# A change to a kernel

A Trainium2 kernel in raw Bass for eight cores. Each change is traced through the code before it is run; then its result is given, and at the end why.

## The inputs

From the reference program:

~~~python
D_MODEL = 2048
BATCH = 4
SEQ = 2048
DEPTH = 1
DA_HEADS = 8
DA_HEAD_DIM = 64
D_ATTN = DA_HEADS * 2 * DA_HEAD_DIM
ROPE_THETA = 500000.0
ROT_DIM = DA_HEAD_DIM // 4
Q_BLOCK = 128
D_CONV = 1024
CONV_WIDTH = 31
NORM_EPS = 1e-6
SUBLN_EPS = 1e-5
LN_EPS = 1e-5
SPLITS = (D_ATTN, D_ATTN, D_ATTN, D_ATTN, 2 * D_CONV, D_CONV, D_MODEL, D_MODEL)
D_IN = D_ATTN * 4 + 2 * D_CONV + D_CONV + 2 * D_MODEL
kernel_name = 'hybrid_diffattn_conformer_gated_merge'
def setup_inputs(seed: int = 0) -> dict:
    key = jax.random.key(seed)
    ks = jax.random.split(key, 20)
    f32 = jnp.float32
    L = DEPTH
    def nrm(k, shape, scale):
        return jax.random.normal(k, shape, f32) * scale
    return {
        'x': jax.random.normal(ks[0], (BATCH, SEQ, D_MODEL), f32),
        'norm_pre_w': 1.0 + nrm(ks[1], (L, D_MODEL), 0.01),
        'w_in': nrm(ks[2], (L, D_MODEL, D_IN), D_MODEL ** -0.5),
        'lambda_q1': nrm(ks[3], (L, DA_HEAD_DIM), 0.1),
        'lambda_k1': nrm(ks[4], (L, DA_HEAD_DIM), 0.1),
        'lambda_q2': nrm(ks[5], (L, DA_HEAD_DIM), 0.1),
        'lambda_k2': nrm(ks[6], (L, DA_HEAD_DIM), 0.1),
        'subln_w': 1.0 + nrm(ks[7], (L, 2 * DA_HEAD_DIM), 0.01),
        'w_o_attn': nrm(ks[8], (L, D_ATTN, D_MODEL), D_ATTN ** -0.5),
        'b_glu': nrm(ks[9], (L, 2 * D_CONV), 0.01),
        'w_dw': nrm(ks[10], (L, CONV_WIDTH, D_CONV), CONV_WIDTH ** -0.5),
        'b_dw': nrm(ks[11], (L, D_CONV), 0.01),
        'ln_g': 1.0 + nrm(ks[12], (L, D_CONV), 0.01),
        'ln_b': nrm(ks[13], (L, D_CONV), 0.01),
        'w_pw2': nrm(ks[14], (L, D_CONV, D_MODEL), D_CONV ** -0.5),
        'b_pw2': nrm(ks[15], (L, D_MODEL), 0.01),
        'w_out': nrm(ks[16], (L, D_MODEL, D_MODEL), D_MODEL ** -0.5),
        'norm_post_w': 1.0 + nrm(ks[17], (L, D_MODEL), 0.01),
    }
~~~

## The kernel

This version passes the check below. Parts that the changes do not touch are left out, as marked.

~~~python
import collections
import math
from contextlib import ExitStack
import numpy as np
import ml_dtypes
import concourse.bass as bass
import concourse.mybir as mybir
from concourse.bass_utils import run_bass_kernel_spmd
F32 = mybir.dt.float32
BF16 = mybir.dt.bfloat16
I32 = mybir.dt.int32
AF = mybir.ActivationFunctionType
ALU = mybir.AluOpType
AX = mybir.AxisListType
D = 2048
S = 2048
NB = 4
DIN = 11264
C_Q, C_K, C_V, C_ZA, C_GLU, C_ZC, C_GA, C_GC = 0, 1024, 2048, 3072, 4096, 6144, 7168, 9216
LAM_INIT = 0.8 - 0.6 * math.exp(-0.3 * 0)
ROPE_THETA = 500000.0
CF_BGLU, CF_BDW, CF_LNG, CF_LNB, CF_BPW2, CF_WPRE, CF_SUBLN, CF_N = 0, 16, 24, 32, 40, 56, 72, 200
CW_N = 512
CB_ID, CB_TRI, CB_P32, CB_N = 0, 128, 256, 288
FAMILY = {"glu_v": ("gluT", "gluA", "gluU"), "root_v": ("rs", "dg", "dgx"), "sumsq_v": ("s1", "s2"),
# ... lines 26 to 31 left out
COUNTED_ON = {piece: name for name, pieces in FAMILY.items() for piece in pieces}
class Book:
    def __init__(self, nc, es, sems, known=None):
        self.nc, self.es, self.sems, self.known = nc, es, sems, known
        self.now, self.at = {}, {}
    def sem(self, name):
        if name not in self.sems:
            self.sems[name] = self.es.enter_context(self.nc.semaphore(name))
        return self.sems[name]
    def step(self, name, key, by):
        assert (name,) + key not in self.at, (name, key)
        on = COUNTED_ON.get(name, name)
        self.now[on] = self.now.get(on, 0) + by
        self.at[(name,) + key] = self.now[on]
        return self.sem(on), by
    def done(self, name, *key):
        return self.step(name, key, 1)
    def landed(self, name, *key):
        return self.step(name, key, 16)
    def made(self, name, *key):
        return COUNTED_ON.get(name, name), self.known[(name,) + key] if self.known is not None else 0
class Lane:
    def __init__(self, eng, book):
        self.eng, self.book, self.passed = eng, book, {}
    def wait_ge(self, name, value):
        if value > self.passed.get(name, 0):
            self.passed[name] = value
            self.eng.wait_ge(self.book.sem(name), value)
def panel_cols():
    def rng(c, n=256):
        return list(range(c, c + n))
    def dims(c, j):
        return [c + 64 * hc + 8 * jj + d for jj in (2 * j, 2 * j + 1) for hc in range(16) for d in range(8)]
    p = [rng(C_GLU + 128 * c, 128) + rng(C_GLU + 1024 + 128 * c, 128) for c in range(8)]
    p += [rng(C_ZA + 256 * g) for g in range(4)]
    p += [dims(C_Q, j) for j in range(4)] + [dims(C_K, j) for j in range(4)]
    p += [rng(C_V), rng(C_V + 256), rng(C_ZC), rng(C_V + 512), rng(C_ZC + 256), rng(C_V + 768), rng(C_ZC + 512), rng(C_ZC + 768)]
    for k in range(8):
        p += [rng(C_GA + 256 * k), rng(C_GC + 256 * k)]
    return p
P_GLU, P_ZA, P_Q0, P_Q, P_K0, P_K, P_F = 0, 8, 12, 13, 16, 17, 28
P_V = (20, 21, 23, 25)
P_ZC = (22, 24, 26, 27)
LAST = {0: 2, 1: 2, 2: 3}
ND = 144
class Half:
    def __init__(self, half):
        self.half = half
        if half == 0:
            self.first, self.no, self.halo, self.nx = 0, 1152, 0, 0
            self.xg = ((0, 384), (384, 384), (768, 384))
            self.xtg = ()
            self.fg = ((0, 384), (384, 384), (768, 384))
            self.slots = ((0, 2), (2, 2), (4, 2), (6, 2), (8, 1))
            self.fill = ((('v', 1), ('z', 0, 1)), (('v', 2), ('z', 2)), (('z', 3), ('v', 3), ('z', 4)), (('z', 5, 6, 7),))
        else:
            self.first, self.no, self.halo, self.nx = 1152, 896, 32, 1152
            self.xg = ((0, 288), (288, 320), (608, 320))
            self.xtg = tuple((160 * k, 160) for k in range(7))
            self.fg = ((0, 448), (448, 448))
            self.slots = ((0, 1), (1, 2), (3, 2), (5, 2))
            self.fill = ((('v', 1), ('z', 0)), (('z', 1), ('v', 2)), (('z', 2, 3), ('v', 3)), (('z', 4, 5, 6, 7),))
        self.nh = self.no + self.halo
        self.nu = self.no + 32
        self.nt = self.no // 128
        self.nk = (self.no + self.nx) // 128
        self.kg = [(self.halo + c, n, self.first + c, True) for c, n in self.fg]
        if self.nx:
            self.kg += [(c, 384, c, False) for c in (0, 384, 768)]
    def steps(self):
        out = []
        for si, (q0, nq) in enumerate(self.slots):
            t0 = self.first // 128 + q0
            lst = []
            if nq == 2:
                lst.append([(t0, 0, 256, 0, True), (t0 + 1, 128, 128, 256, True)])
                lst += [[(k, 0, 256, 0, False), (k + 1, 0, 256, 256, False)] for k in range(0, t0, 2)]
            else:
                r = t0 % 4
                ent = [(t0 - r + i, 0, 128, 128 * i, False) for i in range(r)] + [(t0, 0, 128, 128 * r, True)]
                lst.append(ent)
                lst += [[(k + i, 0, 128, 128 * i, False) for i in range(4)] for k in range(0, t0 - r, 4)]
            for n, ent in enumerate(lst):
                out.append((si, q0, nq, ent, n == 0, n == len(lst) - 1))
        return out
class Bump:
    def __init__(self, base, at=0):
        self.base, self.at = base, at
    def bf(self, n):
        v = self.base[:, self.at // 2:self.at // 2 + n]
        self.at += 2 * n
        return v
    def f32(self, n):
        v = self.base[:, self.at // 2:self.at // 2 + 2 * n].bitcast(F32)
        self.at += 4 * n
        return v
    def skip(self, n):
        self.at += n
        return self
def memory(nc, H, ps, mem):
    NO, NH, NU, NX, HALO, NT, NK = H.no, H.nh, H.nu, H.nx, H.halo, H.nt, H.nk
    XM, FM = max(n for _, n in H.xg), max(n for _, n in H.fg)
    NG = len(H.fg)
    KG = H.kg
    half = H.half
    NA = 6
    def sb(name, cols, dt):
        return mem.enter_context(nc.sbuf_tensor("%s%d" % (name, half), [128, cols], dt))[:, :]
    hTo_a = sb("hTo", 16 * NH, BF16)
    hTx_a = sb("hTx", 16 * NX, BF16) if NX else None
    wring = sb("wring", 16384, BF16)
    zoz_a = sb("zoz", NT * 1024, BF16)
    uT_a = sb("uT", 8 * NU, BF16)
    R1 = sb("R1", NH, F32)
    cfs = sb("cfs", CF_N + 2 + 17, F32)
    cbs = sb("cbs", CB_N, BF16)
    small = sb("small", 600, F32)
    nt = small[:, 56:128]
    r1 = sb("r1", 48640 if half == 0 else 38336, BF16)
    hTo = hTo_a.rearrange("p (a n) -> p a n", a=16)
    hTx = hTx_a.rearrange("p (a n) -> p a n", a=16) if NX else None
    uT = uT_a.rearrange("p (c n) -> p c n", c=8)
    zoz = zoz_a.rearrange("p (i n) -> p i n", i=NT)
    ident = cbs[:, CB_ID:CB_ID + 128]
    tri = cbs[:, CB_TRI:CB_TRI + 128]
# ... lines 157 to 176 left out
    ssqh = small[:, 324:396].rearrange("p (h i) -> p h i", h=8)
    rstdh = small[:, 396:468].rearrange("p (h i) -> p h i", h=8)
    onesf = small[:, 468:596]
    ssqp, rstdp = small[:, 324:396], small[:, 396:468]
    ssq4 = small[:, 596:600]
    m = Bump(r1)
    So = m.f32(NH)
    Sx = m.f32(NX) if NX else None
    So_end = m.at
    u4 = m.bf(4 * NU).rearrange("p (j n) -> p j n", j=4)
    wdg = [m.bf(1024).rearrange("p (k n) -> p k n", k=32) for k in range(2)]
    ysq = m.f32(FM)
    md = Bump(r1)
    dgx = [md.f32(128) for k in range(9)] if NX else []
    mq = Bump(r1, So_end)
    xsq = [mq.f32(4 * XM) for k in range(2)]
    m.at = max(m.at, mq.at)
    z_at = m.at
    ta = [m.f32(XM) for k in range(2)]
    tg_b = [m.f32(XM) for k in range(2)]
    mz = Bump(r1, z_at)
    zat = [mz.f32(512) for k in range(2)]
    assert mz.at <= m.at
    dg = [m.f32(128) for k in range(3)]
    rx_at = m.at
    xso = [m.f32(4 * 160).rearrange("p (a n) -> p a n", a=4) for k in range(4)] if NX else []
    Rx = Bump(r1, rx_at).f32(NX) if NX else None
    xs_at = m.at
    s1 = m.f32(NO)
    s2 = m.f32(NO)
    yT = m.f32(8 * NO).rearrange("p (c n) -> p c n", c=8)
    mx = Bump(r1, xs_at)
    xs = [mx.f32(4 * XM) for k in range(7)]
    assert mx.at <= m.at
    cw = m.f32(CW_N)
    w4v = cw[:, 0:256].rearrange("p (c k) -> p c k", c=8)
    lamv = cw[:, 256:512]
    m = Bump(r1, So_end)
    csb = m.f32(2 * FM)
    crs = m.f32(2 * FM)
    rp = [m.f32(2 * FM) for k in range(2)]
    kst = [m.bf(FM) for k in range(4)]
    m = Bump(r1)
    KT = [m.bf(128 * NK) for k in range(2)]
    QT = [m.bf(NO) for k in range(2)]
    VA = [m.bf(NK * 260).rearrange("p (m h e) -> p m h e", m=NK, h=2) for k in range(2)]
    ET = [m.bf(1024).rearrange("p (c n) -> p c n", c=2) for k in range(3)]
# ... lines 224 to 234 left out
    mo = Bump(zoz_a)
    sga, sgc, f1, f2 = (mo.f32(FM) for k in range(4))
    if NX:
        m2 = Bump(hTx_a)
        ozT = m2.bf(8 * NO).rearrange("p (h n) -> p h n", h=8)
        wopb = [m2.bf(4096).rearrange("p (w a n) -> p w a n", w=2, a=8) for k in range(2)]
    else:
        ozT = m.bf(8 * NO).rearrange("p (h n) -> p h n", h=8)
        wopb = [b.bf(4096).rearrange("p (w a n) -> p w a n", w=2, a=8) for b in (m, mo)]
    mi = Bump(zoz_a)
    xs.append(mi.f32(4 * XM))
    xs = [v.rearrange("p (a n) -> p a n", a=4) for v in xs]
    xsq = [v.rearrange("p (a n) -> p a n", a=4) for v in xsq]
    me = Bump(hTo_a)
    xr = [me.f32(D) for k in range(2)]
    ost = [me.f32(D), me.f32(D) if half == 0 else m.f32(D)]
    mu = Bump(uT_a)
    junkG = mu.bf(D)
    wvs = mu.f32(D)
    v = dict(locals())
    names = [k for k in v if k not in ('nc', 'H', 'mem', 'sb', 'm', 'md', 'mq', 'mz', 'mx', 'mo', 'mi', 'me', 'mu', 'm2')]
    return collections.namedtuple('Mem', names)(*[v[k] for k in names])
class Plan:
    def __init__(self, H):
        self.units = []
        self.loaded, self.panel_end = set(), {}
        self.empties = {}
        self.v_event = {}
        self.pairs = [(h,) + st for h in range(8) for st in H.steps()]
        self.takes = self.ropes = self.outs = self.scales = self.vs = 0
        self.subs = {}
        self.order(H)
    def add(self, *unit):
        self.units.append(unit)
    def panel(self, k):
        for n in range(LAST.get(k, k + 3) + 1):
            if n < P_F and n not in self.loaded:
                self.loaded.add(n)
                self.add('w', n, None, self.panel_end.get(n - 4))
    def take(self, ids, event):
        b = ids[self.takes % len(ids)]
        self.takes += 1
        freed = self.empties.get(b)
        self.empties[b] = event
        return b, freed
    def order(self, H):
        add = self.add
        NX, NT, NK, NG, KG = H.nx, H.nt, H.nk, len(H.fg), H.kg
        def own_run(i):
            add('cast', i)
            add('sq', i)
            if i % 4:
                add('sum', i - 1)
            if i % 4 == 3:
                add('sum', i)
        gnum = {}
        def glu(cc, g):
            self.panel(P_GLU + cc)
            gnum[cc, g] = len(gnum)
            add('glu', cc, g, gnum[cc, g])
            if g == 2:
                self.panel_end[cc] = ('gluP', gnum[cc, g], 0)
        def glu_ev(cc, g):
            add('glu_ev', cc, g, gnum[cc, g])
        for i in range(4):
            add('xl', i, None)
        self.loaded.update((0, 1, 2))
        add('w', 0, ('xs1', 1), None)
        add('xl', 4, ('W01', 0))
        for i in range(5, 8):
            add('xl', i, None)
        add('w', 1, ('xs5', 5), None)
        add('w', 2, None, None)
        for i in range(4):
# ... lines 309 to 355 left out
        def oth_run():
            if nx[0] > 0:
                add('xsum', nx[0] - 1)
                if nx[0] + 3 < NP:
                    add('xtl', nx[0] + 3, None)
            if nx[0] < NP:
                add('xcast', nx[0])
            nx[0] += 1
        glu_ev(2, 2)
        nc_ = [0]
        def next_conv():
            c = nc_[0]
            nc_[0] += 1
            add('conv', c)
            if c + 1 < 8:
                add('shift', c + 1)
                add('wd', c + 1)
# ... lines 373 to 401 left out
        def next_epi():
            if epi[0] < 8:
                add('ln', epi[0])
                epi[0] += 1
        def cs_scale(g):
            add('crs', g, self.scales)
            self.scales += 1
        def rope(pk, isq, g):
            self.panel(pk)
            r, o = self.ropes, self.outs
            self.ropes += 1
            self.outs += 2
            t = self.takes
            got = [self.take(all8, ('rp', r, ci)) for ci in range(2)]
            add('rope', pk, isq, g, r, o, t, got)
            self.panel_end[pk] = ('kqP', t + 1)
        def plain(pk, isq, jp, ci, g):
            self.panel(pk)
            o, t = self.outs, self.takes
            self.outs += 1
            b, freed = self.take(all8, ('ko', o))
            add('plain', pk, isq, 2 * jp + ci, ci, g, o, t, b, freed)
            self.panel_end[pk] = ('kqP', t)
# ... lines 425 to 466 left out
            def piece(c, tiles=tiles, box=box):
                if c == 0:
                    box['v'] = self.vs
                    self.vs += 1
                    event = ('vA' if H.half == 0 or self.vs % 2 else 'vD', box['v'])
                    box['b'] = self.take(ids, event)
                    for kt in tiles:
                        self.v_event[g, kt] = event
                    self.panel(P_V[g])
                self.add('v', g, box['v'], tiles, c, box['b'][0], box['b'][1])
                if c == 2 * len(tiles) - 1:
                    self.panel_end[P_V[g]] = ('vP', box['v'])
            out += [lambda c=c, piece=piece: piece(c) for c in range(2 * len(tiles))]
        return out
    def attention(self, H):
        add, pairs = self.add, self.pairs
        NS, NG, NT, NA = len(H.slots), len(H.fg), H.nt, 6
# ... lines 484 to 487 left out
        def spent(e, us):
            now[e] = (max(now['dve'], now['pe']) if e == 'dve' else now['pe']) + us
        def run_first(q):
            _, _, cost, unit = q.pop(0)
            spent('dve', cost)
            add(*unit)
            if unit[0] == 'osc' and unit[2] == NT - 1:
                scaled.add(unit[1])
        def pump():
            while now['dve'] <= now['pe'] + 1.0:
                for q in (urgent, lazy):
                    if q and q[0][1] <= now['pe']:
                        run_first(q)
                        break
                else:
                    return
        def run_zlate(flush=False):
            while zlate:
                unit = zlate.pop(0)
                add(*unit)
                if unit[0] == 'prod':
                    spent('dve', 0.6)
                if not flush:
                    return
        def run_masks():
            while masks:
                add('mask', *masks.pop(0))
                spent('dve', 0.3)
        def qk(n):
            ent = pairs[n][4]
            pb = 2 * (n % 2)
            add('qk', n, (self.empties.get(pb), self.empties.get(pb + 1)))
            self.empties[pb] = self.empties[pb + 1] = ('exp', n)
            spent('pe', sum(x[2] for x in ent) / 1280.0)
            for k, (kt, qo, qn, o, masked) in enumerate(ent):
                if masked:
                    masks.append((n, k, o))
        def pv(n):
            h, si, q0, nq, ent, first, final = pairs[n]
            add('pv', n, [self.empties.get(4 + x) for x in range(nq)] if first else ())
            spent('pe', 0.16 * sum(x[2] // 128 for x in ent))
            if final:
                finalize(n, h, si, q0, nq)
# ... lines 531 to 570 left out
        def turns(h, ids):
            def turn(i0, i1):
                assert h in scaled
                b, freed = self.take(ids, ('tuA' if h % 2 else 'tuD', h, i0))
                add('turn', h, i0, i1, b, freed)
            return [lambda i0=i0: turn(i0, min(i0 + 5, NT)) for i0 in range(0, NT, 5)]
        def zc(cc, g):
            box = {}
            def piece(c):
                if c == 0:
                    box['b'] = self.take(fb, ('zt', cc, g))
                    self.panel(P_ZC[cc // 2])
                add('zc', cc, g, c, box['b'][0], box['b'][1])
                if c == 3:
                    self.panel_end[P_ZC[cc // 2]] = ('zcP', cc, g)
                    run_zlate(True)
                    add('zev', cc, g, box['b'][0])
                    spent('dve', 0.6)
                    zlate.extend((('tanh', cc, g), ('prod', cc, g)))
# ... lines 590 to 635 left out
    def merge_panel(self, n):
        self.add('w', P_F + n, None, self.panel_end[P_F + n - 4])
    def merge(self, H):
        add, NG = self.add, len(H.fg)
# ... lines 640 to 668 left out
        add, NT = self.add, H.nt
# ... lines 670 to 688 left out
def units(n0, n1):
    return [list(range(k, min(k + 2, n1))) for k in range(n0, n1, 2)]
def bank_of(ps):
    def bank(b, n=512, off=0):
        return ps[:, 512 * b + off:512 * b + off + n]
    return bank
def panel_view(M, k):
    slot = k % 4
    return M.wring[:, 4096 * slot:4096 * (slot + 1)].rearrange("p (a n) -> p a n", a=16)
def token_tile(H, M, kt):
    if kt < H.nx // 128:
        return M.hTx[:, :, 128 * kt:128 * kt + 128]
    c = H.halo + 128 * kt - H.nx
    return M.hTo[:, :, c:c + 128]
def group_view(H, M, g):
    c, n, t0, own = H.kg[g]
    if own:
        return M.hTo[:, :, c:c + n], M.R1[:, c:c + n]
    return M.hTx[:, :, c:c + n], M.Rx[:, c:c + n]
def tiles_of(H, g):
    c, n = H.xg[g]
    return [c, c + 128, c + n - 128]
def tensor(eng, H, M, book, plan, ps):
    w, done, made = Lane(eng, book), book.done, book.made
    bank = bank_of(ps)
    NX, NT, NG = H.nx, H.nt, len(H.fg)
    pairs = plan.pairs
    def weights(k, dc):
        w.wait_ge(*made('W%d%d' % (k % 4, dc // 4), k))
    def own_tokens():
        w.wait_ge(*made('castv', 10))
        w.wait_ge(*made('casta', 11))
    def foreign_tokens():
        w.wait_ge(*made('xcastv', 4 * len(H.xtg) - 2))
        w.wait_ge(*made('xcasta', 4 * len(H.xtg) - 1))
        w.wait_ge(*made('halo', 0))
    def projection(pk, ci, g, b, freed, *event):
        wv, (tok, _) = panel_view(M, pk), group_view(H, M, g)
        n = H.kg[g][1]
        (own_tokens if H.kg[g][3] else foreign_tokens)()
        if freed:
            w.wait_ge(*made(*freed))
        for dc in range(16):
            weights(pk, dc)
            mm = eng.matmul(bank(b, n), lhsT=wv[:, dc, 128 * ci:128 * ci + 128], rhs=tok[:, dc, :], start=(dc == 0), stop=(dc == 15))
        mm.then_inc(*done(*event))
    for what, *a in plan.units:
# ... lines 736 to 936 left out
        elif what == 'gmm':
            i, k = a
            IT = 16 * NG
# ... lines 940 to 955 left out
            mm.then_inc(*done('gP', i, k))
def scalar(eng, H, M, book, plan, ps, io):
    w, done, made = Lane(eng, book), book.done, book.made
    bank = bank_of(ps)
    NX, NT, NG, half = H.nx, H.nt, len(H.fg), H.half
    pairs = plan.pairs
    eng.dma_start(out=M.cfs[:, 0:CF_N], in_=io["cf"]).then_inc(*book.landed('cf'))
    eng.dma_start(out=M.cbs, in_=io["cb"]).then_inc(*book.landed('cb'))
    for what, *a in plan.units:
        if what == 'cast':
            i, = a
            g, q = divmod(i, 4)
            c, n = H.xg[g]
            if q % 2:
                w.wait_ge(*made('cf'))
                w.wait_ge(*made('xs%d' % (i % 8), i))
                for k in range(4):
                    cast = eng.activation(out=M.hTo[:, 4 * q + k, c:c + n], in_=M.xs[i % 8][:, k, 0:n], func=AF.Copy,
                                          scale=M.wpre[:, 4 * q + k:4 * q + k + 1])
                cast.then_inc(*done('casta', i))
        elif what == 'sq':
            i, = a
            n = H.xg[i // 4][1]
            w.wait_ge(*made('xs%d' % (i % 8), i))
            if i >= 2:
                w.wait_ge(*made('sum', i - 2, 2 if (i - 2) % 4 else 1))
            eng.activation(out=M.xsq[i % 2][:, :, 0:n], in_=M.xs[i % 8][:, :, 0:n], func=AF.Square).then_inc(*done('sq', i))
        elif what == 'xcast':
            i, = a
            k, q = divmod(i, 4)
            c, n = H.xtg[k]
            xv = M.xso[i % 4]
            w.wait_ge(*made('xso%d' % (i % 4), i))
            if q % 2:
                for k in range(4):
                    cast = eng.activation(out=M.hTx[:, 4 * q + k, c:c + n], in_=xv[:, k, :], func=AF.Copy, scale=M.wpre[:, 4 * q + k:4 * q + k + 1])
                cast.then_inc(*done('xcasta', i))
            w.wait_ge(*made('xcasta' if q % 2 else 'xcastv', i))
            eng.activation(out=xv, in_=xv, func=AF.Square).then_inc(*done('xsq', i))
        elif what == 'fac':
            g, = a
            c0, n = H.xg[g]
            w.wait_ge(*made('fac', g))
            eng.activation(out=M.R1[:, c0:c0 + n], in_=bank(7, n), func=AF.Copy).then_inc(*done('R1', g))
        elif what == 'oth_spread':
            for g in range(3):
                w.wait_ge(*made('spread', g))
                eng.activation(out=M.Rx[:, 384 * g:384 * g + 384], in_=bank(7 - g, 384), func=AF.Copy).then_inc(*done('Rx', g))
        elif what == 'glu_ev':
            cc, g, n = a
# ... lines 1006 to 1023 left out
        elif what == 'za':
            n, g, tiles = a
            w.wait_ge(*made('rs', 'own', 12))
            w.wait_ge(*made('gluU', 23))
            if n >= 2:
# ... lines 1029 to 1033 left out
        elif what == 'stats':
            def banks(b):
                return ps[:, 512 * b:512 * (b + NG)].rearrange("p (g n) -> p g n", g=NG)[:, :, 0:M.FM]
            w.wait_ge(*made('stat', 0, NG - 1))
            eng.activation(out=M.s1.rearrange("p (g n) -> p g n", g=NG), in_=banks(2), func=AF.Copy).then_inc(*done('mu'))
            w.wait_ge(*made('v1'))
            eng.activation(out=M.s2, in_=M.s2, func=AF.Sqrt, bias=M.eps5).then_inc(*done('v2'))
        elif what == 'ln':
            cc, = a
            w.wait_ge(*made('ln', cc, 1))
            eng.activation(out=M.uT[:, cc, 32:H.nu], in_=M.yT[:, cc, :], func=AF.Silu, scale=M.lng[:, cc:cc + 1],
                           bias=M.lnb[:, cc:cc + 1]).then_inc(*done('u2', cc))
        elif what == 'att_begin':
            w.wait_ge(*made('lam', 1, 1))
            eng.activation(out=M.lamt[:, 2:4], in_=M.lamt[:, 0:2], func=AF.Exp).then_inc(*done('lamE'))
            for o in range(plan.outs - 4, plan.outs):
                w.wait_ge(*made('kst%d' % (o % 4), o))
        elif what == 'v':
            g, v, tiles, c, b, freed = a
            if c == 2 * len(tiles) - 1 and (half == 0 or v % 2 == 0):
# ... lines 1054 to 1056 left out
                if g >= 2:
                    w.wait_ge(*made('pv', max(n for n, pr in enumerate(pairs) if pr[0] == 2 * g - 3)))
                for x, kt in enumerate(tiles):
                    ev = eng.activation(out=M.VA[g % 2][:, kt, :, 0:128], in_=bank(b, 256, 256 * x).rearrange("p (h e) -> p h e", h=2),
# ... lines 1061 to 1118 left out
def vector(eng, H, M, book, plan, ps):
    w, done, made = Lane(eng, book), book.done, book.made
    bank = bank_of(ps)
    NX, NT, NG, half, NU = H.nx, H.nt, len(H.fg), H.half, H.nu
    pairs = plan.pairs
    NP = 4 * len(H.xtg)
    def summed(xv, q, sv, name, i):
        eng.tensor_tensor(out=xv[:, 0:2, :], in0=xv[:, 0:2, :], in1=xv[:, 2:4, :], op=ALU.add).then_inc(*done(name, i, 0))
        w.wait_ge(*made(name, i, 0))
        if q == 0:
            eng.tensor_tensor(out=sv, in0=xv[:, 0, :], in1=xv[:, 1, :], op=ALU.add).then_inc(*done(name, i, 1))
        else:
            eng.tensor_tensor(out=sv, in0=sv, in1=xv[:, 0, :], op=ALU.add).then_inc(*done(name, i, 1))
            w.wait_ge(*made(name, i, 1))
            eng.tensor_tensor(out=sv, in0=sv, in1=xv[:, 1, :], op=ALU.add).then_inc(*done(name, i, 2))
# ... lines 1134 to 1159 left out
    for what, *a in plan.units:
        if what == 'cast':
            i, = a
            g, q = divmod(i, 4)
            c, n = H.xg[g]
            if q % 2 == 0:
                w.wait_ge(*made('cf'))
                w.wait_ge(*made('xs%d' % (i % 8), i))
                eng.tensor_tensor(out=M.hTo[:, 4 * q:4 * q + 4, c:c + n], in0=M.xs[i % 8][:, :, 0:n],
                                  in1=M.wpre[:, 4 * q:4 * q + 4].unsqueeze(2).to_broadcast([128, 4, n]), op=ALU.mult).then_inc(*done('castv', i))
        elif what == 'sum':
            i, = a
            g, q = divmod(i, 4)
            c, n = H.xg[g]
            w.wait_ge(*made('sq', i))
            summed(M.xsq[i % 2][:, :, 0:n], q, M.So[:, c:c + n], 'sum', i)
        elif what == 'xcast':
# ... lines 1177 to 1183 left out
        elif what == 'xsum':
            i, = a
            k, q = divmod(i, 4)
            c, n = H.xtg[k]
            w.wait_ge(*made('xsq', i))
            summed(M.xso[i % 4], q, M.Sx[:, c:c + n], 'xsum', i)
        elif what == 'halo0':
# ... lines 1191 to 1258 left out
                    eng.tensor_tensor(out=M.s2[:, hc], in0=M.s2[:, hc], in1=M.ysq[:, 0:n], op=ALU.add).then_inc(*done('s2', m))
# ... lines 1260 to 1272 left out
            def grouped(v):
                return v.rearrange("p (g n) -> p g n", g=NG)
# ... lines 1275 to 1471 left out
def gpsimd(eng, H, M, book, plan, io):
    w, done, made, landed = Lane(eng, book), book.done, book.made, book.landed
    for what, *a in plan.units:
        if what == 'w':
            k, gate, ended = a
            slot = k % 4
            if gate:
                w.wait_ge(*made(*gate))
            if ended:
                w.wait_ge(*made(*ended))
            for c in range(4):
                eng.dma_start(out=M.wring[:, 4096 * slot + 1024 * c:4096 * slot + 1024 * (c + 1)],
                              in_=io["wp"][k, :, 1024 * c:1024 * (c + 1)]).then_inc(*landed('W%d%d' % (slot, c), k))
        elif what == 'wop':
            pi, ended = a
            w.wait_ge(*made(*ended))
            if not H.nx:
                w.wait_ge(*made('u2', 7))
                w.wait_ge(*made('neglam'))
            eng.dma_start(out=M.wopb[pi % 2].rearrange("p w a n -> p (w a n)"), in_=io["wop"][pi]).then_inc(*landed('wop%d' % (pi % 2), pi))
        elif what == 'zev':
            cc, g, b = a
            c0, n = H.fg[g]
            w.wait_ge(*made('u2', cc))
            w.wait_ge(*made('zt', cc, g))
            eng.tensor_tensor(out=M.zw[g % 2][:, 0:n], in0=M.uT[:, cc, 32 + c0:32 + c0 + n], in1=M.zt[g % 2][:, 0:n], op=ALU.mult).then_inc(*done('zw', cc, g))
        elif what == 'woutA':
            q, = a
            w.wait_ge(*made('mT', 0))
            eng.dma_start(out=M.woutA[:, 4 * q:4 * q + 4, :].rearrange("p a n -> p (a n)"), in_=io["wout"][q]).then_inc(*landed('woutA%d' % q))
        elif what == 'woutB':
            q, ended = a
            w.wait_ge(*made(*ended))
            eng.dma_start(out=M.wring[:, 4096 * q:4096 * (q + 1)], in_=io["wout"][4 + q]).then_inc(*landed('woutB%d' % q))
def sync(eng, H, M, book, plan, io):
    w, made, landed = Lane(eng, book), book.made, book.landed
    NX, NT, NG, NU = H.nx, H.nt, len(H.fg), H.nu
    ksw = io["ks"].rearrange("h (c j d) n -> j (h c) d n", c=2, j=8, d=8)
    qsw = io["qs"].rearrange("h (c j d) n -> j (h c) d n", c=2, j=8, d=8)
    def piece(base, c, n, q):
        at = (base + c) * D + 512 * n * q
        return io["xf"][at:at + 512 * n].rearrange("(p a n) -> p a n", p=128, a=4)
    def scratch(isq, j, g, o):
        c, n, t0, own = H.kg[g]
        at = t0 - H.first if isq else t0
        w.wait_ge(*made('ko', o))
        eng.dma_start(out=(qsw if isq else ksw)[j][:, :, at:at + n], in_=M.kst[o % 4][:, 0:n]).then_inc(*landed('kst%d' % (o % 4), o))
    for what, *a in plan.units:
        if what == 'xl':
            i, gate = a
            g, q = divmod(i, 4)
            c, n = H.xg[g]
            if gate:
                w.wait_ge(*made(*gate))
            if i >= 8:
                w.wait_ge(*made('casta' if i % 2 else 'castv', i - 8))
                w.wait_ge(*made('sq', i - 8))
            eng.dma_start(out=M.xs[i % 8][:, :, 0:n], in_=piece(0, c, n, q)).then_inc(*landed('xs%d' % (i % 8), i))
        elif what == 'xtl':
            i, gate = a
            k, q = divmod(i, 4)
            c, n = H.xtg[k]
            if gate:
                w.wait_ge(*made(*gate))
            if i >= 4:
                w.wait_ge(*made('xsum', i - 4, 2 if q else 1))
            eng.dma_start(out=M.xso[i % 4], in_=piece(H.nh, c, n, q)).then_inc(*landed('xso%d' % (i % 4), i))
        elif what == 'cw':
            eng.dma_start(out=M.cw, in_=io["cw"]).then_inc(*landed('cw'))
        elif what == 'glu_ev':
            cc, g, n = a
            if g == 2:
                if H.halo == 0:
                    w.wait_ge(*made('init', 4))
                w.wait_ge(*made('gluU', n))
                eng.dma_start(out=io["usc"][cc, :, 0:NU], in_=M.uT[:, cc, :]).then_inc(*landed('usc%d' % cc))
        elif what == 'shift':
            cc, = a
# ... lines 1550 to 1553 left out
            for i in range(4):
                eng.dma_start(out=M.u4[32 * i:32 * i + 32, :, 0:NU - 3], in_=v[:, :, i:i + NU - 3]).then_inc(*landed('u4', cc, i))
        elif what == 'csl':
            g, c = a
            n = H.kg[g][1]
            w.wait_ge(*made('cv', 8 * NG - 1))
            if c:
                w.wait_ge(*made('crs', c - 1))
            eng.dma_start(out=M.csb[:, 0:2 * n], in_=io["cst"][g, :, 0:2 * n]).then_inc(*landed('csb', c))
        elif what == 'rope':
            pk, isq, g, r, o, t, got = a
            scratch(isq, 0, g, o)
            scratch(isq, 1, g, o + 1)
        elif what == 'plain':
            pk, isq, j, ci, g, o, t, b, freed = a
            scratch(isq, j, g, o)
        elif what == 'load_head':
            h, = a
            if h >= 2:
                w.wait_ge(*made('qk', max(n for n, pr in enumerate(plan.pairs) if pr[0] == h - 2)))
            else:
                for o in range(plan.outs - 4, plan.outs):
                    w.wait_ge(*made('kst%d' % (o % 4), o))
            eng.dma_start(out=M.KT[h % 2], in_=io["ks"][h, :, 0:128 * H.nk]).then_inc(*landed('KT%d' % (h % 2), h))
            eng.dma_start(out=M.QT[h % 2], in_=io["qs"][h, :, 0:H.no]).then_inc(*landed('QT%d' % (h % 2), h))
        elif what == 'wvec':
            w.wait_ge(*made('mP', 16 * NG - 1))
            eng.dma_start(out=M.wvs, in_=io["wvec"]).then_inc(*landed('wvec'))
        elif what == 'gload':
            i, = a
            w.wait_ge(*made('mH', 16 * NG - 1, 1))
            if i >= 2:
                w.wait_ge(*made('g2', i - 2, 1))
            eng.dma_start(out=M.xr[i % 2], in_=io["xr"][128 * i:128 * i + 128, :]).then_inc(*landed('xr%d' % (i % 2), i))
        elif what == 'gout':
            i, = a
            for hh in range(2):
                w.wait_ge(*made('g2', i, hh))
                eng.dma_start(out=io["out"][i * 128:(i + 1) * 128, 1024 * hh:1024 * hh + 1024],
                              in_=M.ost[i % 2][:, 1024 * hh:1024 * hh + 1024]).then_inc(*landed('out%d%d' % (i % 2, hh), i))
        elif what == 'gend':
            i = NT - 1
# ... lines 1596 to 1603 left out
def build_once(counts):
    nc = bass.Bass("TRN2", target_bir_lowering=False)
    def dram(name, shape, dt, kind="ExternalInput"):
        return nc.dram_tensor(name, shape, dt, kind=kind).ap()
    half_d = dram("half", [1, 1], I32)
    io = {"xf": dram("xf", [S * D], F32),
          "xr": dram("xr", [1152, D], F32),
          "wp": dram("wp", [44, 128, 4096], F32),
          "wop": dram("wop", [8, 128, 4096], F32),
          "wout": dram("wout", [8, 128, 4096], F32),
          "cf": dram("cf", [128, CF_N], F32),
# ... lines 1615 to 1618 left out
          "out": dram("out", [1152, D], F32, kind="ExternalOutput"),
          "usc": dram("usc", [8, 128, 1184], BF16, kind="Internal"),
          "ks": dram("ks", [8, 128, S], BF16, kind="Internal"),
          "qs": dram("qs", [8, 128, 1152], BF16, kind="Internal")}
    with ExitStack() as es:
        ps = es.enter_context(nc.psum_tensor("ps", [128, 4096], F32))[:, :]
        sems, sides = {}, []
        for half in range(2):
            with ExitStack() as mem:
                H = Half(half)
                sides.append((H, memory(nc, H, ps, mem), Book(nc, es, sems, counts[half] if counts else None), Plan(H)))
        def both(eng, program):
            half = eng.value_load(half_d[0:1, 0:1])
            with eng.If(half < 1):
                program(sides[0])
            with eng.Else():
                program(sides[1])
        with nc.Block() as block:
            @block.tensor
            def _(eng):
                both(eng, lambda s: tensor(eng, s[0], s[1], s[2], s[3], ps))
            @block.scalar
            def _(eng):
                both(eng, lambda s: scalar(eng, s[0], s[1], s[2], s[3], ps, io))
            @block.vector
            def _(eng):
                both(eng, lambda s: vector(eng, s[0], s[1], s[2], s[3], ps))
            @block.gpsimd
            def _(eng):
                both(eng, lambda s: gpsimd(eng, s[0], s[1], s[2], s[3], io))
            @block.sync
            def _(eng):
                both(eng, lambda s: sync(eng, s[0], s[1], s[2], s[3], io))
    return nc, [s[2].at for s in sides]
def build():
    counts = build_once(None)[1]
    return build_once(counts)[0]
def host_consts(inputs, H):
    cf = np.zeros((128, CF_N), np.float32)
    inv = (ROPE_THETA ** (-np.arange(0, 16, 2, dtype=np.float64) / 16)).astype(np.float32)
    cst = np.zeros((5, 128, 896), np.float32)
    for g, (c, n, t0, own) in enumerate(H.kg):
# ... lines 1661 to 1663 left out
        cst[g, :, 0:2 * n] = np.tile(cs.transpose(2, 0, 1), (16, 1, 1)).reshape(128, 2 * n)
# ... lines 1665 to 1671 left out
    cw = np.zeros((128, CW_N), np.float32)
# ... lines 1673 to 1677 left out
    cb = np.zeros((128, CB_N), np.float32)
    cb[:, CB_ID:CB_ID + 128] = np.eye(128)
    cb[:, CB_TRI:CB_TRI + 128] = np.arange(128)[:, None] <= np.arange(128)[None, :]
    cb[:, CB_P32:CB_P32 + 32] = np.tile(np.eye(32), (4, 1))
    return cf, cw, cb.astype(ml_dtypes.bfloat16), cst
def feature_major(x, groups):
    out = []
    for c, n in groups:
        v = x[c:c + n].reshape(n, 4, 4, 128).transpose(1, 3, 2, 0)
        out.append(np.ascontiguousarray(v).reshape(-1))
    return np.concatenate(out)
def make_in_maps(inputs):
# ... lines 1690 to 1703 left out
    for core in range(8):
        b = core // 2
        H = Half(core % 2)
        lo = H.first - H.halo
        xf = np.zeros(S * D, np.float32)
        own = feature_major(x[b, lo:lo + H.nh], H.xg)
        xf[0:own.size] = own
        if H.nx:
            oth = feature_major(x[b], H.xtg)
            xf[own.size:own.size + oth.size] = oth
        xr = np.zeros((1152, D), np.float32)
        xr[0:H.no] = x[b, H.first:H.first + H.no]
        cf, cw, cb, cst = host_consts(npin, H)
# ... lines 1717 to 1719 left out
def kernel(**inputs):
    nc = build()
    maps = make_in_maps(inputs)
    res = run_bass_kernel_spmd(nc, maps, core_ids=list(range(8)))
    out = np.empty((NB, S, D), np.float32)
    for core in range(8):
        H = Half(core % 2)
        out[core // 2, H.first:H.first + H.no] = np.asarray(res.results[core]["out"], np.float32)[0:H.no]
    return out
~~~

## The check

Each version is built for the chip and then run in the instruction-level simulator with its race detector on. The run must end, and the outputs must be finite and agree with the reference within bounds. A version can fail by a data race, a semaphore race, a deadlock, NaN or inf, wrong values, a read of memory that it has not written, or a refusal by the build. The simulator fills memory that was never written with NaN and refuses most reads of bytes that still belong to an earlier tile.

## Change 1, to the kernel above

~~~diff
--- before.py
+++ after.py
@@ -74,6 +74,7 @@
 P_ZC = (22, 24, 26, 27)
 LAST = {0: 2, 1: 2, 2: 3}
 ND = 144
+X0_N, X0_W = 6, 768
 class Half:
     def __init__(self, half):
         self.half = half
@@ -95,9 +96,18 @@
         self.nu = self.no + 32
         self.nt = self.no // 128
         self.nk = (self.no + self.nx) // 128
+        self.x0 = {}
+        for q in range(4):
+            a, b = 4 * self.xg[0][1] * q, 4 * self.xg[0][1] * (q + 1)
+            if b <= X0_N * X0_W:
+                self.x0[q] = list(range(a // X0_W, -(-b // X0_W)))
         self.kg = [(self.halo + c, n, self.first + c, True) for c, n in self.fg]
         if self.nx:
             self.kg += [(c, 384, c, False) for c in (0, 384, 768)]
+    def came(self, i):
+        if i in self.x0:
+            return [('x0%d' % d, 0) for d in self.x0[i]]
+        return [('xs%d' % (i % 8), i)]
     def steps(self):
         out = []
         for si, (q0, nq) in enumerate(self.slots):
@@ -116,19 +126,21 @@
         return out
 class Bump:
     def __init__(self, base, at=0):
-        self.base, self.at = base, at
+        self.base, self.at = base if isinstance(base, tuple) else (base,), at
     def bf(self, n):
-        v = self.base[:, self.at // 2:self.at // 2 + n]
+        at, base, size = self.at // 2, self.base[0], self.base[0].shape[1]
+        if at + n > size and len(self.base) > 1:
+            at, base = max(at - size, 0), self.base[1]
+            self.at = 2 * (size + at)
         self.at += 2 * n
-        return v
+        assert at + n <= base.shape[1]
+        return base[:, at:at + n]
     def f32(self, n):
-        v = self.base[:, self.at // 2:self.at // 2 + 2 * n].bitcast(F32)
-        self.at += 4 * n
-        return v
+        return self.bf(2 * n).bitcast(F32)
     def skip(self, n):
         self.at += n
         return self
-def memory(nc, H, ps, mem):
+def memory(nc, H, ps, mem, cfs, cbs, r1a):
     NO, NH, NU, NX, HALO, NT, NK = H.no, H.nh, H.nu, H.nx, H.halo, H.nt, H.nk
     XM, FM = max(n for _, n in H.xg), max(n for _, n in H.fg)
     NG = len(H.fg)
@@ -137,17 +149,15 @@
     NA = 6
     def sb(name, cols, dt):
         return mem.enter_context(nc.sbuf_tensor("%s%d" % (name, half), [128, cols], dt))[:, :]
+    r1 = (r1a, sb("rb", 13824 if half == 0 else 3520, BF16))
     hTo_a = sb("hTo", 16 * NH, BF16)
     hTx_a = sb("hTx", 16 * NX, BF16) if NX else None
     wring = sb("wring", 16384, BF16)
     zoz_a = sb("zoz", NT * 1024, BF16)
     uT_a = sb("uT", 8 * NU, BF16)
     R1 = sb("R1", NH, F32)
-    cfs = sb("cfs", CF_N + 2 + 17, F32)
-    cbs = sb("cbs", CB_N, BF16)
     small = sb("small", 600, F32)
     nt = small[:, 56:128]
-    r1 = sb("r1", 48640 if half == 0 else 38336, BF16)
     hTo = hTo_a.rearrange("p (a n) -> p a n", a=16)
     hTx = hTx_a.rearrange("p (a n) -> p a n", a=16) if NX else None
     uT = uT_a.rearrange("p (c n) -> p c n", c=8)
@@ -180,13 +190,23 @@
     ssqp, rstdp = small[:, 324:396], small[:, 396:468]
     ssq4 = small[:, 596:600]
     m = Bump(r1)
+    s1 = m.f32(NO)
+    s2 = m.f32(NO)
+    yT = m.f32(8 * NO).rearrange("p (c n) -> p c n", c=8)
+    x0 = Bump(r1).f32(16 * H.xg[0][1])
+    mx = Bump(r1)
+    xs = [mx.f32(4 * XM) for k in range(7)]
+    assert mx.at <= m.at
+    cw = m.f32(CW_N)
+    w4v = cw[:, 0:256].rearrange("p (c k) -> p c k", c=8)
+    lamv = cw[:, 256:512]
+    So_at = m.at
     So = m.f32(NH)
     Sx = m.f32(NX) if NX else None
     So_end = m.at
     u4 = m.bf(4 * NU).rearrange("p (j n) -> p j n", j=4)
     wdg = [m.bf(1024).rearrange("p (k n) -> p k n", k=32) for k in range(2)]
-    ysq = m.f32(FM)
-    md = Bump(r1)
+    md = Bump(r1, So_at)
     dgx = [md.f32(128) for k in range(9)] if NX else []
     mq = Bump(r1, So_end)
     xsq = [mq.f32(4 * XM) for k in range(2)]
@@ -200,17 +220,8 @@
     dg = [m.f32(128) for k in range(3)]
     rx_at = m.at
     xso = [m.f32(4 * 160).rearrange("p (a n) -> p a n", a=4) for k in range(4)] if NX else []
+    ysq = m.f32(FM)
     Rx = Bump(r1, rx_at).f32(NX) if NX else None
-    xs_at = m.at
-    s1 = m.f32(NO)
-    s2 = m.f32(NO)
-    yT = m.f32(8 * NO).rearrange("p (c n) -> p c n", c=8)
-    mx = Bump(r1, xs_at)
-    xs = [mx.f32(4 * XM) for k in range(7)]
-    assert mx.at <= m.at
-    cw = m.f32(CW_N)
-    w4v = cw[:, 0:256].rearrange("p (c k) -> p c k", c=8)
-    lamv = cw[:, 256:512]
     m = Bump(r1, So_end)
     csb = m.f32(2 * FM)
     crs = m.f32(2 * FM)
@@ -243,7 +254,11 @@
         wopb = [b.bf(4096).rearrange("p (w a n) -> p w a n", w=2, a=8) for b in (m, mo)]
     mi = Bump(zoz_a)
     xs.append(mi.f32(4 * XM))
-    xs = [v.rearrange("p (a n) -> p a n", a=4) for v in xs]
+    def piece(i):
+        n = H.xg[i // 4][1]
+        v = x0[:, 4 * n * i:4 * n * (i + 1)] if i < 4 else xs[i % 8][:, 0:4 * n]
+        return v.rearrange("p (a n) -> p a n", a=4)
+    xp = [piece(i) for i in range(12)]
     xsq = [v.rearrange("p (a n) -> p a n", a=4) for v in xsq]
     me = Bump(hTo_a)
     xr = [me.f32(D) for k in range(2)]
@@ -252,7 +267,7 @@
     junkG = mu.bf(D)
     wvs = mu.f32(D)
     v = dict(locals())
-    names = [k for k in v if k not in ('nc', 'H', 'mem', 'sb', 'm', 'md', 'mq', 'mz', 'mx', 'mo', 'mi', 'me', 'mu', 'm2')]
+    names = [k for k in v if k not in ('nc', 'H', 'mem', 'sb', 'm', 'md', 'mq', 'mz', 'mx', 'mo', 'mi', 'me', 'mu', 'm2', 'piece')]
     return collections.namedtuple('Mem', names)(*[v[k] for k in names])
 class Plan:
     def __init__(self, H):
@@ -297,9 +312,10 @@
         def glu_ev(cc, g):
             add('glu_ev', cc, g, gnum[cc, g])
         for i in range(4):
-            add('xl', i, None)
+            if i not in H.x0:
+                add('xl', i, None)
         self.loaded.update((0, 1, 2))
-        add('w', 0, ('xs1', 1), None)
+        add('w', 0, ('x02', 0), None)
         add('xl', 4, ('W01', 0))
         for i in range(5, 8):
             add('xl', i, None)
@@ -959,8 +975,6 @@
     bank = bank_of(ps)
     NX, NT, NG, half = H.nx, H.nt, len(H.fg), H.half
     pairs = plan.pairs
-    eng.dma_start(out=M.cfs[:, 0:CF_N], in_=io["cf"]).then_inc(*book.landed('cf'))
-    eng.dma_start(out=M.cbs, in_=io["cb"]).then_inc(*book.landed('cb'))
     for what, *a in plan.units:
         if what == 'cast':
             i, = a
@@ -968,18 +982,20 @@
             c, n = H.xg[g]
             if q % 2:
                 w.wait_ge(*made('cf'))
-                w.wait_ge(*made('xs%d' % (i % 8), i))
+                for load in H.came(i):
+                    w.wait_ge(*made(*load))
                 for k in range(4):
-                    cast = eng.activation(out=M.hTo[:, 4 * q + k, c:c + n], in_=M.xs[i % 8][:, k, 0:n], func=AF.Copy,
+                    cast = eng.activation(out=M.hTo[:, 4 * q + k, c:c + n], in_=M.xp[i][:, k, :], func=AF.Copy,
                                           scale=M.wpre[:, 4 * q + k:4 * q + k + 1])
                 cast.then_inc(*done('casta', i))
         elif what == 'sq':
             i, = a
             n = H.xg[i // 4][1]
-            w.wait_ge(*made('xs%d' % (i % 8), i))
+            for load in H.came(i):
+                w.wait_ge(*made(*load))
             if i >= 2:
                 w.wait_ge(*made('sum', i - 2, 2 if (i - 2) % 4 else 1))
-            eng.activation(out=M.xsq[i % 2][:, :, 0:n], in_=M.xs[i % 8][:, :, 0:n], func=AF.Square).then_inc(*done('sq', i))
+            eng.activation(out=M.xsq[i % 2][:, :, 0:n], in_=M.xp[i], func=AF.Square).then_inc(*done('sq', i))
         elif what == 'xcast':
             i, = a
             k, q = divmod(i, 4)
@@ -1044,6 +1060,7 @@
             eng.activation(out=M.uT[:, cc, 32:H.nu], in_=M.yT[:, cc, :], func=AF.Silu, scale=M.lng[:, cc:cc + 1],
                            bias=M.lnb[:, cc:cc + 1]).then_inc(*done('u2', cc))
         elif what == 'att_begin':
+            w.wait_ge(*made('u2', 7))
             w.wait_ge(*made('lam', 1, 1))
             eng.activation(out=M.lamt[:, 2:4], in_=M.lamt[:, 0:2], func=AF.Exp).then_inc(*done('lamE'))
             for o in range(plan.outs - 4, plan.outs):
@@ -1164,8 +1181,9 @@
             c, n = H.xg[g]
             if q % 2 == 0:
                 w.wait_ge(*made('cf'))
-                w.wait_ge(*made('xs%d' % (i % 8), i))
-                eng.tensor_tensor(out=M.hTo[:, 4 * q:4 * q + 4, c:c + n], in0=M.xs[i % 8][:, :, 0:n],
+                for load in H.came(i):
+                    w.wait_ge(*made(*load))
+                eng.tensor_tensor(out=M.hTo[:, 4 * q:4 * q + 4, c:c + n], in0=M.xp[i],
                                   in1=M.wpre[:, 4 * q:4 * q + 4].unsqueeze(2).to_broadcast([128, 4, n]), op=ALU.mult).then_inc(*done('castv', i))
         elif what == 'sum':
             i, = a
@@ -1503,6 +1521,18 @@
             q, ended = a
             w.wait_ge(*made(*ended))
             eng.dma_start(out=M.wring[:, 4096 * q:4096 * (q + 1)], in_=io["wout"][4 + q]).then_inc(*landed('woutB%d' % q))
+def first_x(eng, x0, sides, io):
+    for d in range(X0_N):
+        load = eng.dma_start(out=x0[:, X0_W * d:X0_W * (d + 1)], in_=io["xf"][128 * X0_W * d:128 * X0_W * (d + 1)].rearrange("(p n) -> p n", p=128))
+        for s in sides:
+            sem, by = s[2].landed('x0%d' % d, 0)
+        load.then_inc(sem, by)
+def first_tables(eng, cfs, cbs, sides, io):
+    for out, src, name in ((cfs[:, 0:CF_N], io["cf"], 'cf'), (cbs, io["cb"], 'cb')):
+        load = eng.dma_start(out=out, in_=src)
+        for s in sides:
+            sem, by = s[2].landed(name)
+        load.then_inc(sem, by)
 def sync(eng, H, M, book, plan, io):
     w, made, landed = Lane(eng, book), book.made, book.landed
     NX, NT, NG, NU = H.nx, H.nt, len(H.fg), H.nu
@@ -1524,9 +1554,10 @@
             if gate:
                 w.wait_ge(*made(*gate))
             if i >= 8:
-                w.wait_ge(*made('casta' if i % 2 else 'castv', i - 8))
-                w.wait_ge(*made('sq', i - 8))
-            eng.dma_start(out=M.xs[i % 8][:, :, 0:n], in_=piece(0, c, n, q)).then_inc(*landed('xs%d' % (i % 8), i))
+                for k in (i - 8, min(i - 7, 3)):
+                    w.wait_ge(*made('casta' if k % 2 else 'castv', k))
+                    w.wait_ge(*made('sq', k))
+            eng.dma_start(out=M.xp[i], in_=piece(0, c, n, q)).then_inc(*landed('xs%d' % (i % 8), i))
         elif what == 'xtl':
             i, gate = a
             k, q = divmod(i, 4)
@@ -1569,6 +1600,7 @@
             scratch(isq, j, g, o)
         elif what == 'load_head':
             h, = a
+            w.wait_ge(*made('u2', 7))
             if h >= 2:
                 w.wait_ge(*made('qk', max(n for n, pr in enumerate(plan.pairs) if pr[0] == h - 2)))
             else:
@@ -1622,11 +1654,14 @@
           "qs": dram("qs", [8, 128, 1152], BF16, kind="Internal")}
     with ExitStack() as es:
         ps = es.enter_context(nc.psum_tensor("ps", [128, 4096], F32))[:, :]
+        cfs = es.enter_context(nc.sbuf_tensor("cfs", [128, CF_N + 2 + 17], F32))[:, :]
+        cbs = es.enter_context(nc.sbuf_tensor("cbs", [128, CB_N], BF16))[:, :]
+        r1a = es.enter_context(nc.sbuf_tensor("r1", [128, 34816], BF16))[:, :]
         sems, sides = {}, []
         for half in range(2):
             with ExitStack() as mem:
                 H = Half(half)
-                sides.append((H, memory(nc, H, ps, mem), Book(nc, es, sems, counts[half] if counts else None), Plan(H)))
+                sides.append((H, memory(nc, H, ps, mem, cfs, cbs, r1a), Book(nc, es, sems, counts[half] if counts else None), Plan(H)))
         def both(eng, program):
             half = eng.value_load(half_d[0:1, 0:1])
             with eng.If(half < 1):
@@ -1639,6 +1674,7 @@
                 both(eng, lambda s: tensor(eng, s[0], s[1], s[2], s[3], ps))
             @block.scalar
             def _(eng):
+                first_tables(eng, cfs, cbs, sides, io)
                 both(eng, lambda s: scalar(eng, s[0], s[1], s[2], s[3], ps, io))
             @block.vector
             def _(eng):
@@ -1648,6 +1684,7 @@
                 both(eng, lambda s: gpsimd(eng, s[0], s[1], s[2], s[3], io))
             @block.sync
             def _(eng):
+                first_x(eng, sides[1][1].x0, sides, io)
                 both(eng, lambda s: sync(eng, s[0], s[1], s[2], s[3], io))
     return nc, [s[2].at for s in sides]
 def build():
@@ -1707,6 +1744,9 @@
         lo = H.first - H.halo
         xf = np.zeros(S * D, np.float32)
         own = feature_major(x[b, lo:lo + H.nh], H.xg)
+        n0 = 4 * H.xg[0][1]
+        rows = own[0:512 * n0].reshape(4, 128, n0).transpose(1, 0, 2).reshape(128, 4 * n0)[:, 0:X0_N * X0_W]
+        own[0:128 * X0_N * X0_W] = rows.reshape(128, X0_N, X0_W).transpose(1, 0, 2).reshape(-1)
         xf[0:own.size] = own
         if H.nx:
             oth = feature_major(x[b], H.xtg)
~~~

### Trace

1. The diff, in order.
 - Constants `X0_N, X0_W = 6, 768`; `Half.x0` maps pieces of group 0 to loads; `came(i)` names the semaphores to wait on.
 - `Bump` takes a pair of bases and moves to the second when the first is full.
 - `memory`: `cfs`, `cbs` and `r1a` (34816 bf16) become shared; `rb` is per half (13824 or 3520). `s1`, `s2`, `yT`, `x0`, `xs`, `cw` move to the front, `So` and the rest behind; `ysq` moves after `xso`; `xp[i]` replaces `xs[i % 8]`.
 - Plan: `xl` is skipped for pieces in `x0`; the gate of `w 0` becomes `('x02', 0)`.
 - Scalar, vector: `came` waits, `xp` operands, a `u2` wait in `att_begin`; first DMAs leave `scalar`.
 - `first_x`, `first_tables` issue before the branch; `xl` reuse waits change; `load_head` waits on `u2`; the host reorders the first six slabs.

2. `Half.x0`. Half 0: n=384, piece width 1536, limit 4608. q=0: 0..1536, loads [0,1]; q=1: [2,3]; q=2: 3072..4608, [4,5]; q=3 ends at 6144, excluded. Half 1: n=288, width 1152. q=0: range(0,2)=[0,1]; q=1: 1152..2304, [1,2]; q=2: 2304..3456, range(3,5)=[3,4]; q=3: 3456..4608, [4,5]. So half 0 still issues `xl 3`, and half 1 issues none of 0..3.

3. Host layout. `own[0:512*n0]` is four pieces of (128, n0) with n0=4·xg[0][1]; the transpose gives per partition the pieces side by side, 4·n0 columns = 6144 or 4608. The cut is 4608 columns. `rows` is then stored load by load, each (128,768). For half 0 the slice 0..589824 is pieces 0 to 2 exactly (3·128·1536=589824), so piece 3 stays at 128·1536·3 = 512·384·3, what `piece(0,c,n,3)` reads with c=0. Half 1: 512·1152=589824, exact. `rows` is a copy through the final reshape of a transposed view, so the write does not alias. This agrees with `x0[:, 4n·i:4n(i+1)]`.

4. Shared tensor addresses. `first_x` uses `sides[1][1].x0`, whose shape is 16·288=4608 floats: columns 0..4608, six loads of 768 exactly. It lies at `r1a` offset 0 in both halves. For half 0 `x0` is 6144 floats = 12288 bf16, within 34816.

5. `Bump` in memory. Half 0: s1, s2 1152 each, yT 9216 floats: 11520 floats = 23040 bf16. xs: 7·1536=10752 floats, below it. cw 512 → 24064 bf16. So 1152 floats → 26368. u4: 4·1184=4736 → 31104; wdg 2048 → 33152. xsq from 26368: 2·3072·... each 1536 floats=3072 bf16 → 32512. m.at = max(66304, 65024) bytes. ta: 768 bf16 each: 33920, 34688; the first tg_b: 34688+768 > 34816, so at = max(-128,0)=0 in rb, self.at = 2·34816; then onward 768, 1536; dg 3·256 → 2304; ysq 768 → 3072. zat from z_at 33152: 1024 → 34176; the second crosses, rb 0..1024, at 35840; m.at after tg_b is 36352, so the assert holds. `Rx` is None.
 Half 1: s1, s2 896, yT 7168: 8960 floats=17920 bf16. xs: XM=320, 7·1280=8960 floats, equal to m.at; assert holds. cw → 18944. So 928 → 20800; Sx 1152 → 23104. u4: 4·928=3712 → 26816; wdg → 28864. xsq 2·2560 → 28224. ta, tg_b 640 each → 31424; dg 768 → 32192; xso 4·1280: 33472, 34752, then rb 1280, 2560; ysq 896 → 3456 ≤ 3520. Rx from rx_at 32192: 2304 → 34496, fits.

6. Rx overlaps xso[0] and xso[1] as before, but xso[2], xso[3] no longer. Earlier Rx ended 2304 bf16 in, the same overlap. ysq previously sat before xsq's end: So_end region with u4, wdg, overlapping xsq. It is now clear of xsq and of Rx in half 1 (Rx ends in r1a, ysq is in rb). Less aliasing there.

7. `dgx` starts at So_at: 9·256=2304 bf16, over So (1856) and part of Sx; before, it was over the same So from 0. Relation unchanged.

8. Attention layout. `KT`, `QT`, `VA`, `ET` from `Bump(r1)`. Half 0: KT 2·1152, QT 2·1152=4608; VA 9·260=2340 each → 9288; ET 3·1024 → 12360, further unseen. Then ozT 9216. `KT`, `QT`, `VA` and `ET` now lie over s1, s2, yT, where before they lay over So, u4, csb. Does KT's load meet yT while `ln` still reads it? `load_head` waits `('u2', 7)`, the last `ln`, which reads yT on ScalarE; u2 counts all eight, ScalarE being FIFO. s1, s2 readers: VectorE normalisation ends in `('ln', cc, 1)`, which `ln` waits for. So KT, QT are closed.
 VA: written by scalar `v` after `att_begin` on the same engine, with the u2 wait, and by VectorE 'vD' (half 1) in an unseen part; VectorE writes there after its own ln instructions, but yT is read by ScalarE `ln`. Does a VectorE VA write order after ScalarE's last `ln` read? VA[0] in half 1: KT 2·2048, QT 2·896 = 5888, VA 16·260=4160 → 10048, 14208; ET 17280. yT covers 3584..17920 bf16. The v units start before or within attention; the first in half 1 uses `self.vs` incremented to 1, odd, so 'vA'; the second 'vD'. The VectorE `att_begin` and `v` branches are left out (lines 1275 to 1471), so its waits cannot be seen.

9. Also the VA ones columns: who sets them, and the lambda work reads `cw` in r1 (lamv). `cw` at 23040..24064 (half 0) and 17920..18944 (half 1). Half 0 readers of lamv end at 'lam'; `att_begin` waits on it. Half 0 ozT etc. end beyond 21576 plus unseen; the unseen allocations of lines 224 to 234 decide whether they reach cw. The VectorE ones memset is unseen.

10. Now rope buffers: `csb, crs, rp, kst` from So_end, FM=384 (half 0): each 1536 bf16 from 26368: csb, crs, rp×2 → 32512; kst 4·384 → 34048. They fit beside yT. Do they overlap live things: u4, wdg (conv finished via the `cv` wait in `csl`), ta? As before relative to So_end for u4 and wdg; ysq, formerly at So_end+u4+wdg, 33152..33920 in half 0, under kst, is now away, and ta takes its place. Half 1: 23104 + 4·1792=30272, kst 3584 → 33856. That reaches xso[0], [1] and Rx at 32192..34496. Rx is still read by foreign K rope scaling. Before the change the relation of So_end to rx_at: u4 3712, wdg 2048, ysq 896 made 6656; z_at was 29760 in shifted terms (28864+896). ta, tg_b → 32320, dg → 33088 = rx_at. Now rx_at is 32192. kst ends at 33856 in both. So previously kst (30272..33856) overlapped Rx by 768 too; now by 1664: kst[2] from 32064, kst[3] 32960..33856.

11. Test that: kst[k] is FM=448 floats? `m.bf(FM)`: 448 bf16 each, not 896. So kst spans 30272..32064, ending before 32192. Step 10's overlap disappears; half 0 likewise ends 32512+1536=34048, where each is 384. Rx is clear.

12. xs reuse. `xl` i=8..11 writes xs[0..3], which overlay x0. Half 0: x0 piece k occupies 1536k.. and xs[k] the same span; i−8=k and k+1 are waited. Half 1: x0 piece k at 1152k..1152(k+1); xs[k] at 1280k..1280k+1280 floats. k=0: 0..1280 touches pieces 0 and 1. k=1: 1280..2560: pieces 1, 2. k=2: 2560..3840: pieces 2, 3. k=3: 3840..5120: 3. The wait on (i−8, min(i−7,3)) covers these. Pieces 4..7: xs[4] at 5120 floats lies beyond x0's 4608 end; half 0 xs[4] at 6144, x0 ends 6144. xs[7] is in zoz. Width of xp for i=4..7 is group 1's n: right.

13. `xl 4` is gated by `('W01', 0)`, `w 0` by `('x02', 0)`, `w 1` by `('xs5', 5)`: a chain without a cycle. Semaphores x00..x05 each have one increment of 16. In `first_x` both Books record the step while `then_inc` runs once; the names reach 16 in both. `step`'s assertion sees each key once per Book. `xs0..xs3` in half 1 now count only i=8..11, via the recorded values.

14. New `u2` wait in `att_begin` before `lam`: ScalarE itself produces u2 earlier in its own queue, if all `ln` units precede `att_begin`; `wop` in half 0 already waits on u2. Sync's `load_head` wait: heads 0 and 1 load before attention; if an `ln` unit stood after something needing KT, a cycle would arise, but `next_epi` interleaves ln with the projection stretch. The stretch's flush is unseen; the same-queue order of `att_begin` after `ln` rests on it. If it were otherwise, the ScalarE would hang at build of counts.

15. SBUF sum, half 0: 34816+13824=48640 bf16, the old total; half 1 38336, the old total. cfs, cbs shared. r1 is outside the half stacks, so no growth. No tile straddles the bases. `zat` split per buffer is fine.

16. So at 24064 vs `xsq`, xs: xs no longer below So; xso's `Sx` distinct. Early writers of s1/s2/yT over xs and x0: conv on VectorE/ScalarE follows own casts and sq, as the old xs_at overlay did; same pairing (s1 at xs start). x0 in half 0 is within xs's span, so the same consumers free it.

17. Weighing. No printed access fails. The riskiest is the attention buffers over yT: KT, QT closed by `w.wait_ge(*made('u2', 7))` in `load_head`, the ScalarE VA writes by `att_begin`; ET is written by ScalarE. The VectorE VA writes of half 1 remain, their waits unseen; a race there would be the likeliest fault. The forecast is a pass.

Verdict before the run: it passes the check (chance of passing: 66 in 100).

### Result

The version passed the check. It also gave the right result on a Trainium2 chip.

## Why change 1 passed

A near version read memory that it had not written, or went out of bounds:

~~~text
RuntimeError: Attempt to read data for sbuf tensor r10 (id: 8) accessed memory that's potentially conflicting with
  - r11 (line 149, 
~~~

From that version to this one (the hunks that bear on the fault; 3 others are left out):

~~~diff
--- before.py
+++ after.py
@@ -127,17 +127,19 @@
 class Bump:
     def __init__(self, base, at=0):
-        self.base, self.at = base, at
+        self.base, self.at = base if isinstance(base, tuple) else (base,), at
     def bf(self, n):
-        v = self.base[:, self.at // 2:self.at // 2 + n]
+        at, base, size = self.at // 2, self.base[0], self.base[0].shape[1]
+        if at + n > size and len(self.base) > 1:
+            at, base = max(at - size, 0), self.base[1]
+            self.at = 2 * (size + at)
         self.at += 2 * n
-        return v
+        assert at + n <= base.shape[1]
+        return base[:, at:at + n]
     def f32(self, n):
-        v = self.base[:, self.at // 2:self.at // 2 + 2 * n].bitcast(F32)
-        self.at += 4 * n
-        return v
+        return self.bf(2 * n).bitcast(F32)
     def skip(self, n):
         self.at += n
         return self
-def memory(nc, H, ps, mem, cfs, cbs):
+def memory(nc, H, ps, mem, cfs, cbs, r1a):
     NO, NH, NU, NX, HALO, NT, NK = H.no, H.nh, H.nu, H.nx, H.halo, H.nt, H.nk
     XM, FM = max(n for _, n in H.xg), max(n for _, n in H.fg)
@@ -148,5 +150,5 @@
     def sb(name, cols, dt):
         return mem.enter_context(nc.sbuf_tensor("%s%d" % (name, half), [128, cols], dt))[:, :]
-    r1 = sb("r1", 48640 if half == 0 else 38336, BF16)
+    r1 = (r1a, sb("rb", 13824 if half == 0 else 3520, BF16))
     hTo_a = sb("hTo", 16 * NH, BF16)
     hTx_a = sb("hTx", 16 * NX, BF16) if NX else None
@@ -1655,9 +1657,10 @@
         cfs = es.enter_context(nc.sbuf_tensor("cfs", [128, CF_N + 2 + 17], F32))[:, :]
         cbs = es.enter_context(nc.sbuf_tensor("cbs", [128, CB_N], BF16))[:, :]
+        r1a = es.enter_context(nc.sbuf_tensor("r1", [128, 34816], BF16))[:, :]
         sems, sides = {}, []
         for half in range(2):
             with ExitStack() as mem:
                 H = Half(half)
-                sides.append((H, memory(nc, H, ps, mem, cfs, cbs), Book(nc, es, sems, counts[half] if counts else None), Plan(H)))
+                sides.append((H, memory(nc, H, ps, mem, cfs, cbs, r1a), Book(nc, es, sems, counts[half] if counts else None), Plan(H)))
         def both(eng, program):
             half = eng.value_load(half_d[0:1, 0:1])
~~~

The load before the branch is where it could most easily have broken. `first_x(eng, sides[1][1].x0, sides, io)` writes through half 1's view, while a half 0 core's casts and squares read through half 0's `xp`.

The passing version makes both views slices of one tensor, `r1a = es.enter_context(nc.sbuf_tensor("r1", ...))`, allocated outside the per-half `mem` stacks. `x0 = Bump(r1).f32(16 * H.xg[0][1])` starts at its column 0 in both halves, and the largest, 6144 floats or 12288 bf16, fits in 34816.

The near version allocated `r1 = sb("r1", 48640 if half == 0 else 38336, BF16)` inside each half's `mem`. The names `r10` and `r11` come from `"%s%d" % (name, half)`. Half 0's stack is closed before half 1 allocates, so the bytes overlap. The message matches: a read for `r10` met memory that conflicts with `r11`. The pair is likely half 0's first read of `x0` and `first_x`'s write.

The rule comes from the stated check and the message: bytes belong to the tensor that wrote them, so most reads through another tensor are refused even at the same address. `cfs` and `cbs` were already shared there, and no `x0` wait is among the hunks shown.

The trace in hindsight. The forecast was right. Step 4 decided it, "lies at `r1a` offset 0 in both halves", without saying that ownership needs it; step 17 called the attention buffers riskiest.

Step 6, "xso[2], xso[3] no longer": they never overlapped `Rx`, 2304 against 2560 for two pieces. Its "overlapping xsq" is false: `ysq` began 6784 and 5760 past `So_end`, `xsq` ended at 6144 and 5120.

Step 9, "decide whether they reach cw": the printed `wopb[0]` already ends at 25672 or beyond unless `m` is rebound; its `wop` load waits on `neglam`.

Step 14, "would hang at build of counts": there `made` gives 0 and no wait is issued.

Step 16, "xs no longer below So", is the wrong way round: seven `xs` now lie below `So` (in half 0 they end at 21504 and `So` starts at 24064), and before the change they lay above it.

Step 11 corrects step 10's `kst` width.

Steps 8, 9, 14 and 17 lean on left-out lines. The result settles the VectorE `VA` doubt for this run.

To carry over. When a load is moved ahead of a branch whose arms have their own allocations, check that writer and both readers use one tensor allocated outside the arms, not merely the same address, and that both views start at the same offset.
